# A change to a kernel

A Trainium2 kernel in raw Bass. Each change is traced through the code before it is run; then its result is given, and at the end why.

## The inputs

From the reference program:

~~~python
D_MODEL = 1024
BATCH = 1
SEQ = 512
DEPTH = 1
N_HEADS = 8
HEAD_DIM = 64
N_KV_GROUPS = 2
HEADS_PER_GROUP = N_HEADS // N_KV_GROUPS
ATTN_WIDTH = N_HEADS * HEAD_DIM
KV_WIDTH = N_KV_GROUPS * HEAD_DIM
CMP_BLOCK = 32
CMP_STRIDE = 16
CMP_HIDDEN = 128
SEL_BLOCK = 64
SEL_TOP = 16
WINDOW = 512
Q_CHUNK = 64
FORCE_BONUS = 1.0e4
NEG_INF = -1.0e30
CONV_CH = 512
CONV_WIDTH = 31
FFN_DIM = 2816
FFN_CONV_WIDTH = 3
NORM_EPS = 1e-6
IN_SIZES = (ATTN_WIDTH, KV_WIDTH, KV_WIDTH, KV_WIDTH, KV_WIDTH, KV_WIDTH, KV_WIDTH,
            3 * N_HEADS, 2 * CONV_CH, 2 * D_MODEL)
N_IN = sum(IN_SIZES)
DEPTH_2 = 2
GRID_W = 64
Q_BLOCK = 128
EPS = 1e-6
ROPE_THETA = 10000.0
A_HEADS = 8
A_KV_HEADS = 2
A_GROUPS = A_HEADS // A_KV_HEADS
A_Q = A_HEADS * HEAD_DIM
A_KV = A_KV_HEADS * HEAD_DIM
A_OUT = A_Q
B_HEADS = 8
B_NOPE = 64
B_ROPE = 32
B_V = 64
B_Q_LORA = 256
B_KV_LORA = 128
B_OUT = B_HEADS * B_V
C_HEADS = 16
C_KV_HEADS = 4
C_GROUPS = C_HEADS // C_KV_HEADS
WINDOW_2 = 128
def setup_inputs(seed=0):
    out = dict(first_inputs(seed))
    for name, value in second_inputs(seed + 1).items():
        if name != "x":
            out[name + "_2"] = value
    return out
def setup_inputs(seed=0):
    import zlib
    import numpy as np
    out = dict(_drawn_inputs(seed))
    spreads = {}
    factors = {'cmp_pe_k': 8.0,
     'cmp_pe_v': 2.926,
     'conv_dw_b': 3.756,
     'conv_ln_g': 2.813,
     'conv_ln_b': 7.92,
     'ffn_dw_b': 4.115,
     'norm_w_2': 8.0,
     'ada_b_2': 4.52,
     'a_q_norm_2': 8.0,
     'a_k_norm_2': 8.0,
     'b_q_lora_norm_2': 8.0,
     'b_kv_lora_norm_2': 8.0,
     'b_w_uq_2': 3.18,
     'b_w_uk_2': 3.374,
     'c_sink_2': 8.0,
     'final_norm_2': 2.842}
    for name, (base, spread) in spreads.items():
        noise = np.random.default_rng([zlib.crc32(name.encode()), seed]).standard_normal(out[name].shape)
        drawn = base * np.exp(spread * noise) if base else spread * noise
        out[name] = __import__('jax').numpy.asarray(drawn.astype(out[name].dtype))
    for name, factor in factors.items():
        out[name] = (out[name] * factor).astype(out[name].dtype)
    return out
~~~

## The kernel

This version passes the check below. Parts that the changes do not touch are left out, as marked.

~~~python
from contextlib import ExitStack
import numpy as np
import concourse.bass as bass
from concourse import mybir
F32 = mybir.dt.float32
F32R = mybir.dt.float32r
I32 = mybir.dt.int32
ACT = mybir.ActivationFunctionType
ALU = mybir.AluOpType
AX_X = mybir.AxisListType.X
P = 128
T = 512
TT = T // P
D = 1024
DC = D // P
# ... lines 16 to 18 left out
HD = 64
# ... lines 20 to 23 left out
CONV_CH = 512
CC = CONV_CH // P
# ... lines 26 to 65 left out
PREP_V = (15, 16, 17, 18)
PREP_K = {12: 0, 14: 1, 20: 2, 24: 3}
PREP_Q = {11: 0, 13: 1, 21: 2, 25: 3}
PREP_R = {10: 0, 17: 1}
KEY_ROPE = 1
AB_FILL = [("ega", 3), ("egb", 0), ("egb", 1), ("egb", 2), ("egb", 3)]
EOUT_FIRST = {32: ((0, 0, 3),), 33: ((0, 3, 6),), 34: ((1, 0, 7), (0, 6, 7)), 35: ((2, 0, 7),)}
# ... lines 73 to 79 stand in the diff
CMP_S, CMP_TURN, CMP_O, N_HIGH = (1, 3, 5, 7), (5, 7, 9, 11), (13, 15, 16, 17), (18, 20, 28, 36)
def n_slope(h):
    return 2.0 ** -(h + 1)
# ... lines 83 to 94 left out
RAW_E, RAW_O = (("ecq", 0), ("ecq", 1), ("eckv", 0)), (("oq", 0), ("oq", 1), ("oq", 2))
# ... lines 96 to 103 left out
class Signal:
    def __init__(self, sem, name, known, found):
        self.sem, self.name, self.known, self.found, self.n = sem, name, known, found, 0
    def up(self, key, by=1):
        self.n += by
        self.found[(self.name, key)] = self.n
        return self.sem, by
    def at(self, key):
        return self.sem, self.known.get((self.name, key), 1)
class Banks:
    def __init__(self, tiles, signals, known, found):
        self.tiles, self.signals, self.known, self.found = tiles, signals, known, found
        self.last, self.turn = {}, {}
    def take(self, pe, pool, key):
        n = self.turn.get(pool, 0)
        self.turn[pool] = n + 1
        b = pool[n % len(pool)]
        if b in self.last:
            name, step = self.known.get(("freed", self.last[b]), ("sq_ready", "x"))
            pe.wait_ge(*self.signals[name].at(step))
        self.last[b] = key
        self.found[("bank", key)] = b
        return self.tiles[b]
    def of(self, key):
        return self.tiles[self.known.get(("bank", key), 0)]
    def freed(self, key, signal, step):
        self.found[("freed", key)] = (signal.name, step)
LIN, SC, TR, OB = (0, 1), (2, 3), (4, 5), (6, 7)
WIDE = LIN + SC
H_BANKS = (6, 7)
UP, CACT = (0, 1, 2, 3, 6, 7), (4, 5)
# ... lines 135 to 139 left out
def program(nc, d, out, known):
    found = {}
    ctx = ExitStack()
    with ctx:
# ... lines 144 to 146 left out
        def signal(name):
            signals[name] = Signal(ctx.enter_context(nc.semaphore(name)), name, known, found)
            return signals[name]
        bank = Banks([ctx.enter_context(nc.psum_tensor(f"bank{b}", [P, 512], F32)) for b in range(8)],
                     signals, known, found)
# ... lines 152 to 168 left out
        ident, ones = sb("ident", [P]), sb("ones", [2])
# ... lines 170 to 173 left out
        xbuf = sb("xbuf", [XB])
        with nc.sbuf_tensor("arena", [P, AB], F32) as arena:
# ... lines 176 to 182 left out
        xT = xbuf[:].rearrange("p (c t) -> p c t", c=DC)
        place = [0]
        def area(n, at=None):
# ... lines 186 to 191 left out
        def col(name, i=0, n=1):
            return cols[:, COLS[name][0] + i:COLS[name][0] + i + n]
# ... lines 194 to 196 left out
        rms1, sq1 = arena[:, place[0]:place[0] + T], arena[:, place[0] + T:place[0] + 2 * T]
# ... lines 198 to 211 left out
        hs = sb("hs", [2, T])
# ... lines 213 to 234 left out
        sqt = sb("sqt", [2, T])
        modc, modp = sb("modc", [2, 3 * DC]), sb("modp", [2, 3 * DC])
        sq_sum = {"n1": sq1, "n2": arena[:, tail + T:tail + 2 * T], "f": ua[:, 0, :], "e": ua[:, 1, :]}
# ... lines 238 to 274 left out
        def raw_n(k):
            return qkr[:, k, :], qkr[:, 8 + k, :] if k < 4 else ysplit[:, k - 4, :]
        def raw_e(k):
            return yhi(k), ylo(k)
        def raw_o(k):
# ... lines 280 to 296 left out
        loaded, n1g_load = signal("loaded"), signal("n1g_load")
# ... lines 298 to 301 left out
        pe_did = signal("pe_did")
# ... lines 303 to 306 left out
        act_did = signal("act_did")
# ... lines 308 to 311 left out
        dve_did = signal("dve_did")
# ... lines 313 to 315 left out
        xload = [signal(f"xload{c}") for c in range(DC)]
# ... lines 317 to 326 left out
        def ab_scale(p, half, qt, n=1):
# ... lines 328 to 339 left out
        def p3c(i, half, sink=0):
# ... lines 341 to 346 left out
        def _(pe):
            mm = nc.tensor.matmul
# ... lines 349 to 352 left out
            def unit(name, i, src=h_parts, first=None, inline=True, pool=WIDE, extra=None):
                u = UNIT[(name, i)]
                s = u % WS
                state = {}
                def piece(k):
                    if k == 0:
                        pe.wait_ge(w_split.sem, u + 1)
                        state["b"] = bank.take(pe, pool, (name, i))
                    if first:
                        pe.wait_ge(*first(k))
                    b = state["b"]
                    hi, lo = src(k)
                    for part, (w, x) in enumerate(((whi, hi), (whi, lo), (wlo, hi))):
                        m = mm(b[:, :], w[:, s, k * P:(k + 1) * P], x,
                               start=(k == 0 and part == 0), stop=(k == DC - 1 and part == 2))
                    if extra:
                        m = extra(k, s)
                    if k == DC - 1:
                        m.then_inc(*unit_done.up(u))
                if inline:
                    for k in range(DC):
                        piece(k)
                return piece
            def bias(tag, layer, j, k, s):
                if k == 0:
                    pool = BIAS_BANK if j < 2 else (found[("bank", (SUM_OF[tag], "sum"))],)
                    bank.take(pe, pool, (tag, "bias", j))
                b = bank.tiles[found[("bank", (tag, "bias", j))]]
                for w in (whi, wlo):
                    m = mm(b[:, 0:2], w[:, s, k * P:(k + 1) * P], shr[:, layer, k, :],
                           start=(k == 0 and w is whi), stop=(k == DC - 1 and w is wlo), skip_group_check=True)
# ... lines 384 to 393 stand in the diff
                        spread_()
                    return bias(tag, layer, 1, k, s)
                unit(*units[0], src=src, first=lambda k: dve_did.at((tag, "rlo", k)), pool=RAW_BANKS, extra=first_extra)
                unit(*units[1], src=src, pool=RAW_BANKS, extra=second_extra)
                unit(*units[2], src=src, pool=RAW_BANKS, extra=lambda k, s: bias(tag, layer, 2, k, s))
            def gate_unit():
                u = UNIT[("tok", 2)]
                pe.wait_ge(w_split.sem, u + 1)
                b = bank.take(pe, WIDE, ("tok", 2))
# ... lines 403 to 420 left out
            def sums(name, c, n, src=None, ready=None, pool=TR):
# ... lines 422 to 424 left out
                b = bank.tiles[found[("bank", (name, "sum"))]]
# ... lines 426 to 429 left out
                m.then_inc(*pe_did.up((name, "sum", c)))
# ... lines 431 to 433 left out
            def sums_part(name, b, part, at=0):
                if part == 0:
                    pe.wait_ge(*dve_did.at((name, "acc", DC - 2)))
                    src = sq_sum[name]
                else:
                    pe.wait_ge(*sq_ready.at((name, DC - 1)))
                    src = sqt[:, known.get(("sqslot", (name, DC - 1)), 0), :]
                for tt in range(TT):
# ... lines 442 to 454 stand in the diff
                    m = sums_part(name, b, x)
                if x:
                    m.then_inc(*pe_did.up((name, "sum")))
            def spread(name, c0, pool=TR, at=0, key="spread"):
                pe.wait_ge(*dve_did.at((name, "stat")))
                b = bank.take(pe, pool, (name, key))
                for tt in range(TT):
                    m = mm(b[:, tt * P:(tt + 1) * P], stat[:, c0, at + tt:at + tt + 1].to_broadcast([P, P]),
                           ident[:, :], start=True, stop=True)
                m.then_inc(*pe_did.up((name, key)))
# ... lines 465 to 490 left out
            def n_values(s):
# ... lines 492 to 495 left out
                b = bank.tiles[found[("bank", ("O", "N", s // TT))]]
                for kt in range(qt + 1):
                    for half in range(2):
                        m = mm(b[64 * half:64 * half + 64, qt * P:(qt + 1) * P],
                               vtok[:, kt, br * P + half * HD:br * P + half * HD + HD],
                               npt[:, s % 2, half, kt * P:(kt + 1) * P], start=(kt == 0), stop=(kt == qt),
                               skip_group_check=True)
# ... lines 503 to 534 left out
            for i in range(CONV_FIRST):
# ... lines 536 to 538 left out
                else:
                    pe.wait_ge(w_split.sem, u + 1)
                b = bank.take(pe, CONV_BANKS, ("conv", i))
# ... lines 542 to 548 stand in the diff
                       start=(k == 0 and w is whi), stop=False)
            for i in range(CONV_FIRST):
                u = UNIT[("conv", i)]
                b = bank.tiles[found[("bank", ("conv", i))]]
                for k in range(DC):
                    if i == 0:
                        pe.wait_ge(*dve_did.at(("n1", "rlo", k)))
# ... lines 556 to 562 stand in the diff
                unit("conv", i, src=raw_n, pool=CONV_BANKS)
            def compress_first():
                hb = bank.take(pe, TR, "hid")
# ... lines 566 to 600 left out
            for i in range(n + 4):
# ... lines 602 to 609 left out
                if i % TT == 0:
                    part = unit(*(("ga", i // TT) if i < n else ("gb", 0)), inline=False, pool=N_FILL)
# ... lines 612 to 614 left out
                    n_values(i - 3)
                if i >= 6 and (i - 6) % TT == 0:
                    n_spread((i - 6) // TT)
# ... lines 618 to 630 stand in the diff
                u = UNIT[("y", i)]
                pe.wait_ge(w_split.sem, u + 1)
                for half, pool in ((0, SC), (1, OB)):
# ... lines 634 to 636 left out
                    b = bank.take(pe, pool, ("y", i, half))
                    for k in range(4):
                        kk = 4 * half + k
                        for part, (w, x) in enumerate(((whi, yhi(kk)), (whi, ylo(kk)), (wlo, yhi(kk)))):
                            m = mm(b[:, :], w[:, u % WS, kk * P:(kk + 1) * P], x,
                                   start=(k == 0 and part == 0), stop=(k == 3 and part == 2))
                m.then_inc(*unit_done.up(u))
            for i in range(DC):
                unit("wout", i, first=(lambda k: dve_did.at(("m", k))) if i == 0 else None)
            for i in range(2 * FC):
                part = unit("up", i, src=y_parts, first=(lambda k: dve_did.at(("n2lo", k))) if i == 0 else None,
                            inline=False, pool=UP)
# ... lines 649 to 655 stand in the diff
                b = bank.tiles[n]
                u = UNIT[("down", i)]
                hi, lo = h_parts(i % DC)
                for part, (w, x) in enumerate(((whi, hi), (whi, lo), (wlo, hi))):
                    m = mm(b[:, :], w[:, u % WS, n * P:(n + 1) * P], x,
# ... lines 661 to 666 left out
            for part in (2, 3, 7), (6, 4, 5, 1, 0):
                for i in range(2):
                    down_rows(i)
                    for n in part:
                        if n == 4 and i == 0:
                            pe.wait_ge(*dve_did.at(("ada", ADA_UP - 1)))
                        if i == 0:
                            bank.take(pe, (n,), ("down", n))
                        m = down_block(i, n)
                    if n == 0:
                        m.then_inc(*unit_done.up(UNIT[("down", i)]))
            for i in range(2, LATE):
                down_rows(i)
# ... lines 680 to 693 stand in the diff
                    down_block(i, n)
            down_rows(FC - 1)
            for n in range(DC):
                for i in range(LATE if n >= 2 else FC - 1, FC):
# ... lines 698 to 700 left out
                    elif i == FC - 1:
                        m.then_inc(*pe_did.up(("down", n)))
            def head_sums(c):
                pe.wait_ge(*sq_ready.at(("qk", c)))
                if c == 0:
                    bank.take(pe, TR, ("qk", "sum"))
                b = bank.tiles[found[("bank", ("qk", "sum"))]]
                for tt in range(TT):
                    m = mm(b[:, tt * 10 + 2 * c:tt * 10 + 2 * c + 2],
# ... lines 710 to 716 stand in the diff
            sums("cq", 1, 2)
            for c in range(5):
                unit(*(("eq", c) if c < 4 else ("ek", 0)), pool=E_BANKS)
# ... lines 720 to 723 left out
            unit("ev", 0, pool=E_BANKS)
# ... lines 725 to 729 left out
            for tt in range(TT):
                for g in range(2):
                    at = EY + tt * 10 + 8 + g
                    m = mm(b[g * HD:(g + 1) * HD, tt * P:(tt + 1) * P], statf[:, at:at + 1].to_broadcast([P, HD]),
# ... lines 734 to 736 left out
            unit("ega", 1, pool=AB_FILL_BANK[:1])
            unit("ega", 2, pool=AB_O[:1])
            def ab_scores(s):
                p, qt = ab_steps[s]
# ... lines 741 to 747 stand in the diff
                if p < 4:
                    for part, (q, k) in enumerate(((p, 8), (4 + p, 8), (p, 9))):
                        for half in range(2):
                            rows = slice(64 * half, 64 * half + 64)
                            m = mm(banks[half][:, :], qkr[rows, q, qt * P:(qt + 1) * P], qkr[rows, k, :],
# ... lines 753 to 773 left out
            def ab_values(s):
# ... lines 775 to 778 left out
                b = bank.tiles[found[("bank", ("O", "AB", p))]]
                for kt in range(TT):
                    for half in range(2):
                        v = ev[:, kt, half * HD:half * HD + HD] if p < 4 \
                            else vB[:, kt, (2 * p - 8 + half) * HD:(2 * p - 7 + half) * HD]
                        m = mm(b[64 * half:64 * half + 64, qt * P:(qt + 1) * P], v,
                               abt[:, s % 2, half, kt * P:(kt + 1) * P], start=(kt == 0), stop=(kt == TT - 1),
                               skip_group_check=True)
                m.then_inc(*pv_done.up(("AB", s)))
            def values_b(tt):
                b = bank.take(pe, AB_FILL_BANK, ("vB", tt))
                mm(b[:, :], eckv[:, tt * P:(tt + 1) * P], uv, start=True, stop=True)\
                    .then_inc(*pe_did.up(("vB", tt)))
            def key_prep(j):
                b = bank.take(pe, AB_FILL_BANK, ("KN", j))
                mm(b[:, :], uk[:, j * P:(j + 1) * P], eckv[:, :], start=True, stop=True).then_inc(*pe_did.up(("KN", j)))
# ... lines 795 to 806 left out
            for i in range(n + 4):
# ... lines 808 to 826 left out
                for j, k0, k1 in EOUT_FIRST.get(i, ()):
                    if k0 == 0:
                        eout[j] = unit("eout", j, src=e_parts, first=lambda k: dve_did.at(("ey", k)), inline=False,
                                       pool=EOUT_BANKS)
                    for k in range(k0, k1):
                        eout[j](k)
            for j in range(len(eout)):
# ... lines 834 to 840 stand in the diff
            for i in range(2):
                unit("ok", i, pool=O_BANKS)
            for i in range(2):
                unit("ov", i, pool=O_BANKS)
            turn_unit("ov", 0, otmp[:, 0, :])
            unit("og", 0, pool=C_FILL[1:])
# ... lines 847 to 866 left out
            def c_values(p):
# ... lines 868 to 872 left out
                for kt in range(TT):
                    q0 = max(kt - 1, 0)
                    nq = min(kt + 1, TT - 1) - q0 + 1
                    for half in range(2):
                        g = p // 4 * 2 + half
                        m = mm(b[64 * half:64 * half + 64, q0 * P:(q0 + nq) * P], ov[:, kt, g * HD:(g + 1) * HD],
                               pt_c(p, half, kt, q0 - kt + 1, nq), start=(kt == 0), stop=(kt == TT - 1),
                               skip_group_check=True)
# ... lines 881 to 909 left out
        def _(pool):
            g = nc.gpsimd
            g.memset(ident[:, :], 0.0).then_inc(*pool_did.up("ident0"))
            g.memset(ones[:, :], 1.0).then_inc(*pool_did.up("ones"))
# ... lines 914 to 979 left out
            low_half(u % WS, 1).then_inc(*pool_did.up("gates low"))
            pool.wait_ge(*pool_did.at("gates low"))
# ... lines 982 to 1007 left out
            for c in Z_POOL:
                g.tensor_tensor(xT[:, c, :], xT[:, c, :], rsb, ALU.mult).then_inc(*pool_did.up(("res", c)))
        @block.sync
        def _(sp):
            sp.dma_start(cols[:, 0:DC], d["cols"][:, 0:DC]).then_inc(*n1g_load.up("n1g", 16))
            def load(turn, s, wait):
# ... lines 1014 to 1016 left out
                src = d["w"][bass.ds(u, 1)] if wait else d["w"][u:u + 1]
                sp.dma_start(raw[:, s, :], src.rearrange("a p n -> (a p) n")).then_inc(landed[s].sem, 16)
            load(0, 0, False)
            for c in range(0, DC, 2):
                sp.dma_start(xT[:, c, :], d["xT"][c]).then_inc(*xload[c].up(0, 16))
# ... lines 1022 to 1030 left out
            for i in Z_STORE:
                sp.wait_ge(*(pool_did if i in Z_POOL else dve_did).at(("res", i)))
                sp.dma_start(out[i], xT[:, i, :]).then_inc(*stored.up(i, 16))
            sp.wait_ge(*stored.at(Z_STORE[-1]))
        @block.scalar
        def _(act):
            A = nc.scalar.activation
            sqn = [0]
            def square(name, c, src, ready, scale=1.0):
                s = sqn[0] % 2
                if sqn[0] >= 2:
                    act.wait_ge(*sqkeys[sqn[0] - 2])
# ... lines 1043 to 1050 stand in the diff
                    sqkeys.append(pe_did.at((name, "sum", c)))
                sqn[0] += 1
                if ready is not None:
                    act.wait_ge(*ready)
                A(sqt[:, s, :], src, ACT.Square, scale=scale).then_inc(*sq_ready.up((name, c)))
            sqkeys = []
            def root(name, n=TT):
                b = bank.of((name, "sum"))
                act.wait_ge(*dve_did.at((name, "square")))
                A(stat[:, 0, 0:n], b[:, 192:192 + n], ACT.Sqrt).then_inc(*act_did.up((name, "root")))
                if name != "z":
                    x = 2 * ROOTS.index(name)
                    A(table[:, x:x + 2], ones[:, :], ACT.Tanh).then_inc(*act_did.up((name, "table")))
            def raw_high(tag, c, src, gain, ready):
                act.wait_ge(*ready)
                A(src(c)[0], xT[:, c, :], ACT.Copy, scale=gain).then_inc(*act_did.up((tag, "rhi", c)))
# ... lines 1067 to 1074 left out
            def h_high(name, first=0, n=DC, shift=None):
                for c in range(first, n):
                    act.wait_ge(*dve_did.at((name, "hs", c)))
# ... lines 1078 to 1081 left out
                            .then_inc(*act_did.up((name, "hhi", c)))
            for c in range(1, DC, 2):
                act.dma_start(xT[:, c, :], d["xT"][c]).then_inc(*xload[c].up(0, 16))
# ... lines 1085 to 1091 stand in the diff
                    act.wait_ge(*dve_did.at(("n1", "rlo", c - 2)))
                A(bank.tiles[XG_BANKS[c % 2]][:, :], xT[:, c, :], ACT.Copy, scale=col("n1g", c))\
                    .then_inc(*act_did.up(("n1", "xg", c)))
                if c == 0:
                    A(bank.tiles[ACC_BANK][:, :], xT[:, c, :], ACT.Square).then_inc(*act_did.up(("n1", "sq0")))
                else:
                    square("n1", c, xT[:, c, :], None)
# ... lines 1099 to 1102 left out
            root("n1")
            act.wait_ge(*pe_did.at(("n1", "spread")))
            A(rms1, bank.of(("n1", "spread"))[:, :], ACT.Copy).then_inc(*act_did.up(("n1", "rsb")))
# ... lines 1106 to 1117 left out
            act.wait_ge(*dve_did.at(("n1", "hs", DC - 1)))
# ... lines 1119 to 1217 left out
            def gb_evac(i):
                act.wait_ge(*unit_done.at(UNIT[("gb", i)]))
                A(gbt[:, i, :], bank.of(("gb", i))[:, :], ACT.Tanh, scale=0.5).then_inc(*act_did.up(("gb", i)))
                bank.freed(("gb", i), act_did, ("gb", i))
            for i in range(DC):
# ... lines 1223 to 1226 left out
                if i == 4:
                    for c in range(CC):
# ... lines 1229 to 1234 left out
                        A(hs[:, c % 2, :], cacc[:, c, :], ACT.Tanh, scale=0.5).then_inc(*act_did.up(("zt", c)))
# ... lines 1236 to 1242 left out
            for i in range(DC):
                act.wait_ge(*dve_did.at(("m", i)))
                act.dma_start(xT[:, i, :], d["xT"][i]).then_inc(*xload[i].up(1, 16))
            act.dma_start(cact, d["c"]).then_inc(*c_load.up("c", 16))
            for i in range(DC):
                square("n2", i, xT[:, i, :], dve_did.at(("x1", i)))
                A(yhi(i), xT[:, i, :], ACT.Copy, scale=col("n2g", i)).then_inc(*act_did.up(("n2hi", i)))
            act.wait_ge(*c_load.at("c"))
            A(ada[:, 0, :], cact, ACT.Tanh, scale=0.5).then_inc(*act_did.up("cact"))
            act.wait_ge(*pe_did.at(("n2", "spread")))
            A(spread2, bank.of(("n2", "spread"))[:, :], ACT.Copy).then_inc(*act_did.up("spread2"))
# ... lines 1254 to 1299 left out
            def evac(name, i, dst, func=ACT.Copy, scale=1.0, key=None):
                act.wait_ge(*unit_done.at(UNIT[(name, i)]))
                A(dst, bank.of((name, i))[:, :], func, scale=scale).then_inc(*act_did.up(key or (name, i)))
# ... lines 1303 to 1375 left out
            for i in range(n + 7):
                if i in PREP_V:
                    tt = i - PREP_V[0]
                    prep_copy("vB", tt, vB[:, tt, :], P)
# ... lines 1380 to 1383 left out
                if i in PREP_K:
                    prep_high("KN", PREP_K[i], KN)
                if i in PREP_Q:
# ... lines 1387 to 1393 stand in the diff
                    act.wait_ge(*dve_did.at(("QR", j, "rope")))
                    for pair in (2 * j, 2 * j + 1):
                        for half in range(2):
                            rows, _ = qs_rows(pair, half)
                            A(QS[pair][rows, :], QRraw[rows, :], ACT.Copy).then_inc(*act_did.up(("QR", pair, half, "hi")))
# ... lines 1399 to 1469 left out
            for i in range(DC):
                square("z", i, xT[:, i, :], dve_did.at(("x4", i)))
                if i in Z_POOL:
                    act.wait_ge(*sq_ready.at(("z", i)))
                    A(xT[:, i, :], xT[:, i, :], ACT.Copy, scale=col("fn", i)).then_inc(*act_did.up(("z", "gain", i)))
# ... lines 1475 to 1478 left out
        def _(dve):
# ... lines 1480 to 1487 left out
            def inverse_root(y, b, n, key=None):
                v, t = b[:, 128:128 + n], b[:, 192:192 + n]
                if key in ROOTS:
                    V.reciprocal(t, v).then_inc(*dve_did.up((key, "square")))
                    dve.wait_ge(*act_did.at((key, "root")))
# ... lines 1493 to 1504 left out
            def add_square(name, c):
                x = sqt[:, known.get(("sqslot", (name, c)), 0), :]
                dve.wait_ge(*sq_ready.at((name, c)))
                if c:
                    dve.wait_ge(*dve_did.at((name, "acc", c - 1)))
                    V.tensor_tensor(sq_sum[name], sq_sum[name], x, ALU.add).then_inc(*dve_did.up((name, "acc", c)))
                else:
                    V.tensor_copy(sq_sum[name], x).then_inc(*dve_did.up((name, "acc", c)))
            def raw_low(tag, c, src, gain):
                hi, lo = src(c)
                dve.wait_ge(*act_did.at((tag, "rhi", c)))
# ... lines 1516 to 1524 left out
            def h_split(name, src, gain, shift=None, first=0, n=DC + 1):
                dve.wait_ge(*pe_did.at((name, "spread")))
                b = bank.of((name, "spread"))
                for c in range(first, n):
                    if c < DC:
                        if c >= 2:
                            dve.wait_ge(*dve_did.at((name, "h", c - 2)))
                        V.scalar_tensor_tensor(h_bank(c), src(c), gain(c), b[:, :], ALU.mult, ALU.mult)\
                            .then_inc(*dve_did.up((name, "hs", c)))
# ... lines 1534 to 1545 left out
            def raw_split(tag, units, x, gain, shift):
                src = lambda c: xT[:, c, :]
                raw_scale(tag, units[0], 0, x)
                h_split(tag, src, gain, shift, 0, 3)
                raw_scale(tag, units[1], 1, x + 1)
                h_split(tag, src, gain, shift, 3)
                raw_scale(tag, units[2], 2, x + 2)
            def norm(name, gain, src=lambda c: xT[:, c, :], scale=1.0 / D, shift=None):
                dve.wait_ge(*pe_did.at((name, "sum", DC - 1) if name == "n1" else (name, "sum")))
# ... lines 1555 to 1560 stand in the diff
            for j in range(2):
                link(V.tensor_copy(kcmp[:, j, :], hid[:, 0:2 * NCP]))
# ... lines 1563 to 1578 stand in the diff
                                 ALU.mult))
            dve.wait_ge(*pe_did.at(("n1", "sum")))
            rstd("n1", 0, 1.0 / D)
            def conv_scale(i):
                dve.wait_ge(*unit_done.at(UNIT[("conv", i)]))
                dve.wait_ge(*act_did.at(("n1", "rsb")))
# ... lines 1585 to 1664 left out
            dve.wait_ge(*act_did.at(("convgate", CC - 1)))
# ... lines 1666 to 1721 left out
                    V.tensor_tensor_reduce(np_[:, s % 3, half, 0:L], bank.of(("S", "N", s, half))[:, 0:L],
                                           dist[:, T - L:T], -n_slope(i + 4 * half), 3.0e38, ALU.add, ALU.min,
                                           nmax[:, x:x + 1]).then_inc(*sm_ready.up(("N", s, half)))
# ... lines 1725 to 1775 left out
            def add_conv():
                dve.wait_ge(*dve_did.at(("conv", 0)))
                for c in range(1, CC):
                    dve.wait_ge(*dve_did.at(("conv", c)))
                    if c > 1:
                        dve.wait_ge(*dve_did.at(("mu", "acc", c - 1)))
                    V.tensor_tensor(hs[:, 1, :], cacc[:, 0, :] if c == 1 else hs[:, 1, :], cacc[:, c, :], ALU.add)\
                        .then_inc(*dve_did.up(("mu", "acc", c)))
            def add_var(c):
                x = lambda j: sqt[:, known.get(("sqslot", ("var", j)), 0), :]
                dve.wait_ge(*sq_ready.at(("var", c)))
                if c > 1:
                    dve.wait_ge(*dve_did.at(("var", "acc", c - 1)))
                V.tensor_tensor(hs[:, 1, :], x(0) if c == 1 else hs[:, 1, :], x(c), ALU.add)\
                    .then_inc(*dve_did.up(("var", "acc", c)))
            def neg_mean():
                dve.wait_ge(*pe_did.at(("mu", "sum")))
                V.tensor_scalar(stat[:, 2, 0:TT], bank.of(("mu", "sum"))[:, 0:TT], -1.0 / CONV_CH, None, ALU.mult)\
                    .then_inc(*dve_did.up(("mu", "stat")))
                bank.freed(("mu", "sum"), dve_did, ("mu", "stat"))
            def center(c):
                dve.wait_ge(*pe_did.at(("mu", "spread")))
                V.tensor_tensor(cacc[:, c, :], cacc[:, c, :], bank.of(("mu", "spread"))[:, :], ALU.add)\
# ... lines 1799 to 1801 left out
            def var_rstd():
                dve.wait_ge(*pe_did.at(("var", "sum")))
                rstd("var", 4, 1.0 / CONV_CH)
            def scale_z(c):
                dve.wait_ge(*pe_did.at(("var", "spread")))
                V.tensor_tensor(cacc[:, c, :], cacc[:, c, :], bank.of(("var", "spread"))[:, :], ALU.mult)\
# ... lines 1808 to 1855 left out
            for i in range(DC):
# ... lines 1857 to 1862 left out
                dve.wait_ge(*act_did.at(("gb", i)))
# ... lines 1864 to 1871 left out
            for i in range(DC):
                dve.wait_ge(*unit_done.at(UNIT[("wout", i)]))
                dve.wait_ge(*xload[i].at(1))
# ... lines 1875 to 1883 left out
            dve.wait_ge(*pe_did.at(("n2", "sum")))
# ... lines 1885 to 1957 left out
            for i in range(DC):
# ... lines 1959 to 1962 left out
                V.tensor_tensor(xT[:, i, :], xT[:, i, :], bank.of(("down", i))[:, :], ALU.add)\
                    .then_inc(*dve_did.up(("x2", i)))
                bank.freed(("down", i), dve_did, ("x2", i))
                if i:
                    raw_low("e", i - 1, raw_e, fgn[:, i - 1:i])
# ... lines 1968 to 1973 stand in the diff
                dve.wait_ge(*pe_did.at((name, "spread")))
                for c in range(len(Z_POOL), DC):
                    V.scalar_tensor_tensor(xT[:, c, :], xT[:, c, :], gain(c), bank.of((name, "spread"))[:, :],
                                           ALU.mult, ALU.mult).then_inc(*dve_did.up((key, c)))
                bank.freed((name, "spread"), dve_did, (key, DC - 1))
            dve.wait_ge(*pe_did.at(("fe", "sum")))
            b = bank.of(("fe", "sum"))
# ... lines 1981 to 1995 left out
            def rope(x, t, cos, sin, last):
# ... lines 1997 to 1999 left out
                V.tensor_tensor(x, x, t, ALU.add).then_inc(*dve_did.up(last))
                dve.wait_ge(*dve_did.at(last))
            dve.wait_ge(*pe_did.at(("cq", "sum", 1)))
            rstd("cq", 8, 1.0 / 256)
            link(V.tensor_scalar(stat[:, 9, 0:TT], stat[:, 8, 0:TT], 96.0 ** -0.5, None, ALU.mult))
            dve.wait_ge(*pe_did.at(("ckv", "sum", 0)))
# ... lines 2006 to 2017 left out
            dve.wait_ge(*pe_did.at(("qk", "sum", 4)))
# ... lines 2019 to 2049 left out
                    link(V.tensor_tensor_reduce(abp[:, s % 3, half, :], bank.of(("S", "AB", s, half))[:, :], zero, 1.0,
                                                -3.0e38, ALU.add, ALU.max, nmax[:, x + half:x + half + 1]))
# ... lines 2052 to 2058 left out
            def rope_part(x, part, key):
# ... lines 2060 to 2062 left out
                else:
                    link(V.tensor_tensor(x, x, cosT, ALU.mult))
                    V.tensor_tensor(x, x, ropet, ALU.add).then_inc(*dve_did.up(key))
# ... lines 2066 to 2079 left out
            for i in range(n + 7):
# ... lines 2081 to 2091 left out
                for part in range(2):
                    if i - 1 - part in PREP_R:
                        j = PREP_R[i - 1 - part]
# ... lines 2095 to 2108 stand in the diff
                if i >= 7 and (i - 7) % TT == 0:
                    ab_out((i - 7) // TT)
                if i >= 9 and (i - 9) % TT == 0:
# ... lines 2112 to 2114 left out
                    V.scalar_tensor_tensor(lo, sqt[:, p % 2, :], 0.5, hi.bitcast(F32), ALU.mult, ALU.subtract)\
                        .then_inc(*dve_did.up(("ey", p)))
            def residual(name, i, layer, key):
                dve.wait_ge(*unit_done.at(UNIT[(name, i)]))
                V.scalar_tensor_tensor(xT[:, i, :], bank.of((name, i))[:, :], modc[:, layer, 2 * DC + i:2 * DC + i + 1],
                                       xT[:, i, :], ALU.mult, ALU.add).then_inc(*dve_did.up((key, i)))
                bank.freed((name, i), dve_did, (key, i))
            for i in range(DC):
                residual("eout", i, 0, "x3")
# ... lines 2124 to 2129 stand in the diff
            raw_split("o", RAW_O, 3, lambda c: gn[:, 1, c:c + 1], lambda c: modc[:, 1, c:c + 1])
            V.tensor_scalar(nsink[:, :], col("sink", 0, C_HEADS), -1.0, None, ALU.mult).then_inc(*dve_did.up("nsink"))
            dve.wait_ge(*dve_did.at("nsink"))
            def low(name, i, hi, lo, scale):
# ... lines 2134 to 2150 left out
                    V.tensor_tensor_reduce(p3c(i, half), bank.of(("S", i, half))[:, 0:nk * P],
                                           distC[:, j0:j0 + nk * P], -c_slope(h), nsink[:, h:h + 1],
                                           ALU.add, ALU.min, nmax[:, x:x + 1])\
# ... lines 2154 to 2176 left out
            for i in range(n + 6):
# ... lines 2178 to 2185 left out
                if i >= 9 and (i - 9) % TT == 0:
                    p = (i - 9) // TT
                    dve.wait_ge(*act_did.at(("C", "yhi", p)))
                    V.scalar_tensor_tensor(ylo(p), otmp[:, p % 2, :], 0.5, yhi(p).bitcast(F32),
# ... lines 2190 to 2197 stand in the diff
    import concourse.bacc as bacc
    from concourse.bass_utils import run_bass_kernel_spmd
    a = {k: np.asarray(v) for k, v in inputs.items()}
# ... lines 2201 to 2204 left out
    at = np.cumsum([0, 512, 128, 128, 128, 128, 128, 128, 24, 1024, 2048])
    col = lambda w, start, n=P: w[:, start:start + n]
    pair = lambda w, start, h0, h1: cat(col(w, start + h0 * HD, HD), col(w, start + h1 * HD, HD))
    up, down = a["ffn_w_up"][0], a["ffn_w_down"][0]
# ... lines 2209 to 2284 left out
    half = np.arange(P)[:, None] % 32
# ... lines 2286 to 2309 left out
    _, known = build({})
# ... lines 2311 to 2314 left out
~~~

## The check

Each version is built for the chip and then run in the instruction-level simulator with its race detector on. The run must end, and the outputs must be finite and agree with the reference within bounds. A version can fail by a data race, a semaphore race, a deadlock, NaN or inf, wrong values, a read of memory that it has not written, or a refusal by the build. The simulator fills memory that was never written with NaN and refuses most reads of bytes that still belong to an earlier tile.

## Change 1, to the kernel above

~~~diff
--- before.py
+++ after.py
@@ -73,7 +73,7 @@
 OOUT_FIRST = {28: ((0, 0, 2),), 29: ((0, 2, 4),), 30: ((0, 4, 6),), 31: ((1, 0, 3),), 32: ((1, 3, 6),), 33: ((2, 0, 3),),
               34: ((2, 3, 6), (0, 6, 7)), 35: ((1, 6, 7), (2, 6, 7))}
 OOUT_BANKS, OOUT_REST = (0, 3, 6), (1, 2, 0, 3)
-Z_POOL = (0, 1, 2)
+Z_POOL = (0, 1)
 Z_STORE = (3, 4, 0, 5, 1, 6, 7, 2)
 OG_PARTS = ((0, 1, 2), (3, 4, 5), (), (6, 7))
 TAPS_AT = (1, 1, 1, 1, 4, 1, 3, 1, 2, 1, 3, 2, 3, 3, 3, 2, 3, 2, 3, 1, 3, 2, 3, 2, 3, 3, 3, 1, 3, 2, 3, 2, 2, 2)
@@ -384,10 +384,8 @@
                 return m
             def raw_units(tag, layer, units, src, sums_, spread_):
                 def first_extra(k, s):
-                    if k == 4:
-                        sums_(0)
                     if k == 6:
-                        sums_(1)
+                        sums_()
                     return bias(tag, layer, 0, k, s)
                 def second_extra(k, s):
                     if k == 2:
@@ -442,13 +440,15 @@
                     m = mm(b[:, at + tt:at + tt + 1], src[:, tt * P:(tt + 1) * P], ones[:, 0:1],
                            start=(part == 0 and at + tt == 0), stop=(part == 1), skip_group_check=True)
                 return m
-            def sums_all(name, src, last):
-                pe.wait_ge(*dve_did.at((name, "acc", last)))
-                b = bank.take(pe, TR, (name, "sum"))
-                for tt in range(TT):
-                    m = mm(b[:, tt:tt + 1], src[:, tt * P:(tt + 1) * P], ones[:, 0:1], start=(tt == 0), stop=True,
-                           skip_group_check=True)
-                m.then_inc(*pe_did.up((name, "sum")))
+            def sums_all(names, srcs, last, key):
+                b = bank.take(pe, TR, (key, "sum"))
+                for half, (name, src) in enumerate(zip(names, srcs)):
+                    pe.wait_ge(*dve_did.at((name, "acc", last)))
+                    for tt in range(TT):
+                        x = half * TT + tt
+                        m = mm(b[:, x:x + 1], src[:, tt * P:(tt + 1) * P], ones[:, 0:1], start=(x == 0), stop=True,
+                               skip_group_check=True)
+                m.then_inc(*pe_did.up((key, "sum")))
             def sums_once(name, part=None, pool=TR):
                 for x in (0, 1) if part is None else (part,):
                     b = bank.take(pe, pool, (name, "sum")) if x == 0 else bank.tiles[found[("bank", (name, "sum"))]]
@@ -542,7 +542,7 @@
                 for w, k in [(whi, k) for k in range(DC)] + [(wlo, k) for k in range(DC)] if i == 0 \
                         else [(w, k) for k in range(DC) for w in (whi, wlo)]:
                     if i == 0 and w is whi:
-                        pe.wait_ge(*act_did.at(("n1", "rhi", k)))
+                        pe.wait_ge(*(dve_did if k % 2 else act_did).at(("n1", "rhi", k)))
                     if i == 0 and w is wlo and k == 0:
                         pe.wait_ge(w_split.sem, u + 1)
                     mm(b[:, :], w[:, u % WS, k * P:(k + 1) * P], raw_n(k)[0],
@@ -556,7 +556,7 @@
                     m = mm(b[:, :], whi[:, u % WS, k * P:(k + 1) * P], raw_n(k)[1], start=False, stop=(k == DC - 1))
                 m.then_inc(*unit_done.up(u))
                 if i == 0:
-                    sums_once("n1")
+                    sums_all(("n1",), (sq_sum["n1"],), DC - 1, "n1")
                 if i == 2:
                     spread("n1", 0)
             for i in range(CONV_FIRST, 2 * CC):
@@ -618,13 +618,15 @@
                 if i in CMP_O:
                     cmp_values(CMP_O.index(i))
             for i in range(1, DC):
-                unit("gb", i)
+                part = unit("gb", i, inline=False)
+                for k in range(DC):
+                    part(k)
+                    if (i, k) == (4, 3):
+                        sums_all(("var",), (hs[:, 1, :],), CC - 1, "var")
                 if i == 1:
-                    sums_all("mu", hs[:, 1, :], CC - 1)
+                    sums_all(("mu",), (hs[:, 1, :],), CC - 1, "mu")
                 if i == 2:
                     spread("mu", 2)
-                if i == 3:
-                    sums_all("var", hs[:, 1, :], CC - 1)
                 if i == 4:
                     spread("var", 4)
             for i in range(DC):
@@ -649,7 +651,7 @@
                 for k in range(DC):
                     part(k)
                     if (i, k) == (1, 0):
-                        sums_all("n2", sq_sum["n2"], DC - 1)
+                        sums_all(("n2",), (sq_sum["n2"],), DC - 1, "n2")
                     if (i, k) == (2, 3):
                         spread("n2", 0)
             def down_block(i, n):
@@ -680,14 +682,6 @@
                 for n in (2, 3, 7, 6, 4, 5, 1, 0):
                     m = down_block(i, n)
                 m.then_inc(*unit_done.up(UNIT[("down", i)]))
-            def double_sums(part):
-                if part == 0:
-                    bank.take(pe, TR, ("fe", "sum"))
-                b = bank.tiles[found[("bank", ("fe", "sum"))]]
-                for half, name in enumerate(("f", "e")):
-                    m = sums_part(name, b, part, half * TT)
-                if part:
-                    m.then_inc(*pe_did.up(("fe", "sum")))
             for i in range(LATE, FC - 1):
                 down_rows(i)
                 for n in range(2):
@@ -710,7 +704,8 @@
                            sqt[:, known.get(("sqslot", ("qk", c)), 0), tt * P:(tt + 1) * P], sel2[:, :],
                            start=(c == 0 and tt == 0), stop=(c == 4), skip_group_check=True)
                 m.then_inc(*pe_did.up(("qk", "sum", c)))
-            raw_units("e", 0, RAW_E, raw_e, double_sums, lambda: spread("e", 0, at=TT))
+            raw_units("e", 0, RAW_E, raw_e,
+                      lambda: sums_all(("f", "e"), (sq_sum["f"], sq_sum["e"]), DC - 1, "fe"), lambda: spread("e", 0, at=TT))
             unit("ekr", 0, first=lambda k: dve_did.at(("e", "h", k)), pool=E_BANKS)
             spread("f", 0)
             sums("cq", 0, 2)
@@ -741,7 +736,7 @@
                 if p >= 4 and qt == 0:
                     pe.wait_ge(*dve_did.at(("KN", p - 4)))
                     pe.wait_ge(*dve_did.at(("QN", p - 4)))
-                    pe.wait_ge(*dve_did.at(("QR", (p - 4) // 2)))
+                    pe.wait_ge(*dve_did.at(("QR", "low", p - 4, 1)))
                     if p == 4:
                         pe.wait_ge(*dve_did.at("KR"))
                 banks = [bank.take(pe, AB_S, ("S", "AB", s, half)) for half in range(2)]
@@ -834,7 +829,7 @@
                 eout[j](DC - 1)
             for i in range(len(eout), DC):
                 unit("eout", i, src=e_parts, pool=EOUT_REST)
-            raw_units("o", 1, RAW_O, raw_o, lambda part: sums_once("o", part), lambda: spread("o", 0))
+            raw_units("o", 1, RAW_O, raw_o, lambda: sums_all(("o",), (sq_sum["o"],), DC - 1, "o"), lambda: spread("o", 0))
             for i in range(len(RAW_O), DC):
                 unit("oq", i, first=(lambda k: dve_did.at(("o", "h", k))) if i == len(RAW_O) else None,
                      pool=O_BANKS)
@@ -1043,8 +1038,8 @@
                 found[("sqslot", (name, c))] = s
                 if name == "var":
                     sqkeys.append(dve_did.at((name, "acc", max(c, 1))))
-                elif name in sq_sum and c == DC - 1 and name != "n2":
-                    sqkeys.append(pe_did.at(("fe" if name in "fe" else name, "sum")))
+                elif name == "z" and c == DC - 1:
+                    sqkeys.append(pe_did.at((name, "sum")))
                 elif name in sq_sum:
                     sqkeys.append(dve_did.at((name, "acc", c)))
                 else:
@@ -1085,7 +1080,7 @@
             act.wait_ge(*pool_did.at("ones"))
             A(table[:, 2 * len(ROOTS):], ones[:, :], ACT.Copy).then_inc(*act_did.up("first table"))
             act.wait_ge(*n1g_load.at("n1g"))
-            for c in range(DC):
+            for c in range(0, DC, 2):
                 raw_high("n1", c, raw_n, col("n1g", c), xload[c].at(0))
             for c in range(DC):
                 if c >= 2:
@@ -1387,7 +1382,7 @@
                     prep_high("QN", PREP_Q[i], QN)
                 if i in PREP_R:
                     if PREP_R[i]:
-                        act.wait_ge(*dve_did.at(("QR", PREP_R[i] - 1)))
+                        act.wait_ge(*dve_did.at(("QR", "low", 2 * PREP_R[i] - 1, 1)))
                     prep_copy("QR", PREP_R[i], QRraw, P)
                 if i - 3 in PREP_R:
                     j = PREP_R[i - 3]
@@ -1555,6 +1550,11 @@
                 rstd(name, 0, scale)
                 h_split(name, src, gain, shift)
             link(V.memset(z[:, :, 0:TAPS - 1], 0.0))
+            dve.wait_ge(*n1g_load.at("n1g"))
+            for c in range(1, DC, 2):
+                dve.wait_ge(*xload[c].at(0))
+                V.tensor_scalar(raw_n(c)[0], xT[:, c, :], col("n1g", c), None, ALU.mult)\
+                    .then_inc(*dve_did.up(("n1", "rhi", c)))
             for g in range(2):
                 link(V.memset(blk[64 * g:64 * g + 64, :, :, 1 - g, :], 0.0))
             link(V.memset(hid[:, 0:256], 0.0))
@@ -1563,16 +1563,18 @@
             link(V.memset(vblk, 0.0))
             for c in range(DC):
                 hi, lo = raw_n(c)
+                if c % 2:
+                    dve.wait_ge(*dve_did.at(("n1", "rhi", c)))
                 dve.wait_ge(*act_did.at(("n1", "xg", c)))
                 V.tensor_tensor(lo, bank.tiles[XG_BANKS[c % 2]][:, :], hi.bitcast(F32), ALU.subtract)\
                     .then_inc(*dve_did.up(("n1", "rlo", c)))
-                if c and c < DC - 1:
+                if c:
                     acc = bank.tiles[ACC_BANK][:, :]
                     dve.wait_ge(*act_did.at(("n1", "sq0")))
                     dve.wait_ge(*sq_ready.at(("n1", c)))
                     if c > 1:
                         dve.wait_ge(*dve_did.at(("n1", "acc", c - 1)))
-                    V.tensor_tensor(acc if c < DC - 2 else sq1, acc, sqt[:, known.get(("sqslot", ("n1", c)), 0), :], ALU.add)\
+                    V.tensor_tensor(acc if c < DC - 2 else sq1, acc if c < DC - 1 else sq1, sqt[:, known.get(("sqslot", ("n1", c)), 0), :], ALU.add)\
                         .then_inc(*dve_did.up(("n1", "acc", c)))
             dve.wait_ge(*loaded.at("cols"))
             link(V.tensor_scalar(ctap, col("dww", 0, CC * TAPS).rearrange("p (c n) -> p c n", c=CC), 0.5, None,
@@ -1968,6 +1970,8 @@
                     add_square("f", i - 1)
                     add_square("e", i - 1)
             raw_low("e", DC - 1, raw_e, fgn[:, DC - 1:DC])
+            add_square("f", DC - 1)
+            add_square("e", DC - 1)
             def norm_in_place(name, gain, key):
                 dve.wait_ge(*pe_did.at((name, "sum")))
                 rstd(name, 0, 1.0 / D)
@@ -2095,14 +2099,14 @@
                         if part == 0:
                             dve.wait_ge(*act_did.at(("QR", j)))
                         rope_part(QRraw, part, ("QR", j, "rope"))
-                if i - 4 in PREP_R:
-                    j = PREP_R[i - 4]
-                    for pair in (2 * j, 2 * j + 1):
+                for later, of_two in ((4, 0), (6, 1)):
+                    if i - later in PREP_R:
+                        pair = 2 * PREP_R[i - later] + of_two
                         for half in range(2):
                             rows, beside = qs_rows(pair, half)
                             dve.wait_ge(*act_did.at(("QR", pair, half, "hi")))
                             V.tensor_tensor(QS[pair][beside, :], QRraw[rows, :], QS[pair][rows, :].bitcast(F32), ALU.subtract)\
-                                .then_inc(*dve_did.up(("QR", j) if (pair % 2, half) == (1, 1) else ("QR", pair, half)))
+                                .then_inc(*dve_did.up(("QR", "low", pair, half)))
                 if i % 2 and i < 2 * len(AB_FILL):
                     name, j = AB_FILL[i // 2]
                     gates(name, j, esg[:, j + (4 if name == "egb" else 0), :])
@@ -2124,6 +2128,7 @@
                 if i:
                     raw_low("o", i - 1, raw_o, gn[:, 1, i - 1:i])
                     add_square("o", i - 1)
+            add_square("o", DC - 1)
             raw_low("o", DC - 1, raw_o, gn[:, 1, DC - 1:DC])
             dve.wait_ge(*pe_did.at(("o", "sum")))
             rstd("o", 0, 1.0 / D)
@@ -2190,8 +2195,8 @@
                                            ALU.mult, ALU.subtract).then_inc(*dve_did.up(("oy", p)))
             for i in range(DC):
                 residual("oout", i, 1, "x4")
-                if i:
-                    add_square("z", i - 1)
+                if i < DC - 1:
+                    add_square("z", i)
             norm_in_place("z", lambda c: col("fn", c), "res")
     return found
 def kernel(**inputs):
~~~

### Trace

1. Hunks, in order.
 - `Z_POOL` loses index 2: `xT[:,2,:]` changes engine in the final norm.
 - `raw_units`: one `sums_()` at k == 6 replaces parts at k == 4 and 6.
 - `sums_all` takes lists of names and sources, one TR bank, one `pe_did` increment under `(key,"sum")`.
 - First conv: odd k waits on `dve_did` for `("n1","rhi",k)`.
 - n1 sum goes from `sums_once` to `sums_all`.
 - `gb` loop: the var sum moves into unit 4 after k == 3.
 - n2 call is re-spelt; `double_sums` goes; `raw_units("e")` and `raw_units("o")` use `sums_all`.
 - QR waits take the key `("QR","low",pair,half)`; the low writes are spread over two trips.
 - `sqkeys`: of the names in `sq_sum`, only z's last square waits for PE.
 - ACT does even n1 highs, DVE odd ones.
 - n1 accumulates c = 7 on DVE.
 - f, e, o gain an `add_square` for DC-1; z squares are added in the same trip as the residual.

2. Final norm with index 2 moved. ACT applies the gain only `if i in Z_POOL`, so `xT[:,2,:]` keeps no gain there. DVE runs `range(len(Z_POOL), DC)` = 2..7 with `gain(c)` and the spread bank. Pool does 0 and 1. The store picks `pool_did if i in Z_POOL else dve_did`, so store 2 waits for DVE's `("res",2)`. Each chunk gets gain and scale exactly once. DVE's overwrite of chunk 2 follows `("z","sum")`, which follows ACT's squares.

3. `sums_all` for one name. It takes a bank of TR, waits for `("n1","acc",7)`, and writes columns x = 0..3 with `start` only at x == 0. The Trainium skill states that the first flag clears bits of the whole bank and that later writes without it overwrite where the bit is clear, so columns 1 to 3 hold fresh sums. For `("f","e")`, x = 0..3 is f and 4..7 is e, the same offsets `half * TT` that `double_sums` used. The increment follows the last matmul, under `("fe","sum")`, the name DVE waits for. PE matmuls complete in order, so one increment covers both halves.

4. n1 accumulation by hand. c = 0: ACT squares straight into ACC_BANK. c = 1: output `acc`, input `acc` plus sqt. c = 5: still `acc`. c = 6: output `sq1`, input `acc`. c = 7: output `sq1`, input `sq1`, after waiting for acc 6. All eight squares enter. PE reads `sq1` after acc 7. Could the taken TR bank still be in use as ACC_BANK? The last read of ACC_BANK is at c = 6, which precedes acc 7, and the matmuls follow that wait.

5. Slot reuse in `sqt`. For n1 c = 7 the key is now `dve_did.at(("n1","acc",7))`, an event that now exists. f, e, o at 7 also now have accumulate events, from the three added lines. A missing key would have fallen back to value 1 in `at`; none is missing. z stops at c = 6 (`i < DC - 1`), and `sums_part` waits for acc `DC - 2` = 6 and reads slot 7 directly, while `sqkeys` for z 7 still names the PE sum. No square is counted twice.

6. Odd n1 highs. DVE waits for `n1g` and `xload[c].at(0)`, then writes `raw_n(c)[0]` for c = 1, 3, 5, 7. The low step waits for `("n1","rhi",c)` on odd c; on even c the wait for `xg` c covers the high, since ACT issued it earlier and is strict FIFO. PE waits on `dve_did if k % 2 else act_did`. Later conv units read the odd highs after PE has passed these waits. Could DVE and ACT wait for each other? ACT's `xg` c = 2 waits for rlo 0, which waits for `xg` 0; DVE's odd highs wait only for DMAs, issued by ACT before its compute. The chain advances.
 Operand legality: an SBUF tensor times a [P,1] scalar, within VectorE's forms; the rounded destination is of the kind other DVE instructions here write (the low halves).

7. f and e at k == 6. PE waits for acc 7 of both. DVE's order is x2 7, then raw_low e 6, add f 6, add e 6, raw_low e 7, add f 7, add e 7. ACT's squares of 7 need x2 7 and slots released by the index 6 adds, none of which needs this PE unit. PE's k = 7 then needs rlo 7, already earlier on DVE. No cycle. For o, `add_square("o",7)` precedes raw_low 7; it needs ACT's square after x3 7, again independent of the waiting unit. Bias part 2 reuses the sum bank by `found`, taken at k == 6 of unit 0, well before unit 2.

8. Var sum inside gb 4. The bank at k = 0 comes from WIDE (0 to 3), the sum from TR (4, 5), so the two groups do not share bits. TR turns stay mu sum, mu spread, var sum, var spread. `hs[:,1,:]` holds the var sum until PE reads it; could ACT's `zt` tanh overwrite it first? That reads `cacc` after `scale_z`, which needs the var spread, later on PE than the sum. One dependency is new: gb 4 must get its bank and weights before the var sum. The evacuation order in lines 1223 to 1242 and the high-half splitter are not printed, so no cycle can be read from the printed lines; this remains a risk.

9. QR. `PREP_R` = {10:0, 17:1}. For j = 0: copy at ACT i = 10, rope at DVE 11 and 12, highs at ACT 13, low of pair 0 at DVE 14, of pair 1 at 16. ACT's copy at i = 17 overwrites `QRraw` after `("QR","low",1,1)`, the last reader. For j = 1: rope 18 and 19, highs 20, pair 2 low at 21, pair 3 at 23. Does PE ask for pair 1 too early? It waits for its own pair's half 1, which follows half 0 on DVE. With four steps per p, p = 4..7 would start near 16, 20, 24, 28, after 14, 16, 21, 23; `ab_steps` itself is not printed, but KN and QN of pair 3 come at 24 and 25, later than 23. The old key `("QR", j)` on `dve_did` disappears from both printed waiters.

10. z adds moved a trip earlier. `add_square("z",i)` waits for ACT's square i, which waits for x4 i, just issued by DVE. It only moves the first write of `sq_sum["z"]` to before residual 1. The placement of that buffer is not printed; nothing visible reads it then.

11. Weighing. No certain fault was found. The riskiest new access is DVE's odd high halves, closed by `pe.wait_ge(*(dve_did if k % 2 else act_did).at(("n1", "rhi", k)))` and DVE's own wait before the low half. Left over are a possible cycle around gb 4 in unprinted lines, and aliasing of `sq_sum["z"]`. The forecast is that the version passes.

Verdict before the run: it passes the check (chance of passing: 77 in 100).

### Result

The version failed with a data race.

~~~text
RaceCondition: Single-core race (core 0)
READ(xbuf) without proper synchronization with prior op WRITE(xbuf) that updates xload1 to 16, but this READ only waited on xload1 >= 0. The prior op is SDMA packets on HWDGE queue of Activation (qActDynamicHW) engines 0,1,2,3,4,5,6,7,8,9,10,11,12,13,14,15 (#0 on engine 0).
Prior Instruction I-8419 : ACT DMACopy out=[dt.float32@xbuf_set+512:[[4096, 128], [1, 512]]] in=[dt.float32@in_xT_set+65536:[[512, 128], [1, 512]]] queue=qActDynamicHW mode=Copy oob_is_err=True cce_op=AluOpType.bypass single_packet=False ant_dge_precooked=True  update:S[xload1]+=16
Current Instruction I-8436 : ACT Activation out=[dt.float32@bank6_set:[[512, 128], [1, 512]]] in=[dt.float32@xbuf_set+512:[[4096, 128], [1, 512]], 0, dt.float32@cols_set+1:[[514, 128], [1, 1]], 0] func=ActivationFunctionType.Copy  update:S[act_did]++1
~~~

## Trying a fix

The message says that instruction I-8436 on ACT, the `("n1", "xg", 1)` copy into bank6, reads chunk 1 of `xbuf` while DMA I-8419 may still be writing it: it waited only for `xload1 >= 0`, and the load is complete at 16. Before the change, ACT's `raw_high` loop ran over `range(DC)` and waited for `xload[c].at(0)` on every chunk. `for c in range(0, DC, 2):` removed ACT's waits for odd chunks, yet the following loop still copies and squares all eight. Issuing the odd loads from ACT does not order their landing. At c = 1 no `rlo` wait applies; from c = 3 the order comes only through DVE. ACT needs its own wait before each odd copy, which also covers `square("n1", c, xT[:, c, :], None)`. DVE keeps the odd highs.

~~~diff
--- before.py
+++ after.py
@@ -1086,4 +1086,6 @@
                 if c >= 2:
                     act.wait_ge(*dve_did.at(("n1", "rlo", c - 2)))
+                if c % 2:
+                    act.wait_ge(*xload[c].at(0))
                 A(bank.tiles[XG_BANKS[c % 2]][:, :], xT[:, c, :], ACT.Copy, scale=col("n1g", c))\
                     .then_inc(*act_did.up(("n1", "xg", c)))
~~~

The added wait orders every odd copy and square on ACT after its load, while even chunks remain covered by `raw_high`. All odd DMAs are issued before this loop, so the wait cannot form a cycle, and no count changes. The second use of each `xload` semaphore comes later in ACT's own order. What remains is a fault hidden behind this early one, in the unprinted order around `gb` 4, the QR steps or the placement of `sq_sum["z"]`. Chance of passing: 85 in 100.

The patched version passed the check.

The pass confirms that ACT's missing load wait was the reported fault and that no fault hidden behind it fails the check; the patched version was not run on a chip. The patch cures the fault and keeps DVE's odd highs. Only the wait at c = 1 closes it: for c = 3, 5 and 7, `rlo` already follows all four DVE load waits, so those waits order nothing new, and the try's "ACT needs its own wait before each odd copy" holds only for c = 1. No other printed place needs mending.

## Why change 1 failed

The Trainium skill's page on DMA states that only the full increment of 16 means that the data has landed, and that sets the rule: a reader is safe behind a wait for that count in its own queue, or behind an engine that has waited. Before the change, `act.wait_ge(*ready)` in `raw_high` gave ACT that wait. On a chip, the Copy and the square could take stale bytes of chunk 1.

The trace in hindsight. Step 6 went wrong. It checked who writes and reads `raw_n(c)[0]`, and the waits of DVE and PE, then closed with "The chain advances." It tested ACT's `xg` loop only for deadlock, not for the loop's own input `xT[:, c, :]`, and did not list the waits that left with the odd `raw_high` calls. Running c = 1 by hand would have shown the gap.

Its remark that DVE's odd highs wait "only for DMAs, issued by ACT before its compute" noticed the issue order but did not ask about completion for ACT. It is also inexact: the load behind `n1g_load` is issued by `sp.dma_start`, not by ACT.

Step 11 carried the slip into a wrong forecast. It weighed DVE's new odd highs as the riskiest access, while the fault lay in an old ACT read that had lost its wait. Its two doubts, a cycle around `gb` 4 and aliasing of `sq_sum["z"]`, are not the fault: the patched version leaves both places as they were and passes.

To carry over. When work moves from one engine to another, list the waits that leave the old engine's queue, and check each later read there that relied on them. Issuing a DMA gives the engine that issues it no order behind the full semaphore count before it reads the data.
